# A change to a kernel

A Trainium2 kernel in raw Bass. Each change is traced through the code before it is run; then its result is given, and at the end why.

## The inputs

From the reference program:

~~~python
D_MODEL = 1024
BATCH = 1
SEQ = 1024
DEPTH = 1
HEAD_DIM = 64
D_MIX = D_MODEL
SSM_GROUP = 16
SSM_WIDTH = D_MIX // 4
SSM_GROUPS = SSM_WIDTH // SSM_GROUP
SSM_STATE = 64
DSA_HEADS = (D_MIX - SSM_WIDTH) // (2 * HEAD_DIM)
FOX_HEADS = DSA_HEADS
DSA_WIDTH = DSA_HEADS * HEAD_DIM
FOX_WIDTH = FOX_HEADS * HEAD_DIM
DSA_PATTERNS = ((128, 1), (512, 4), (2048, 16))
DSA_BLOCK = 128
FOX_BLOCK = 128
D_FF = ((8 * D_MODEL // 3 + 255) // 256) * 256
IN_SIZES = (SSM_WIDTH, 3 * DSA_WIDTH, 3 * FOX_WIDTH, FOX_HEADS)
N_IN = sum(IN_SIZES)
RMS_EPS = 1e-6
kernel_name = 'hybrid_s5_dilated_fox_block'
_drawn_inputs = setup_inputs
def setup_inputs(seed: int = 0) -> dict:
    key = jax.random.key(seed)
    ks = jax.random.split(key, 24)
    f32 = jnp.float32
    L, D, G, P, C = DEPTH, D_MODEL, SSM_GROUPS, SSM_STATE, SSM_GROUP
    def nrm(k, shape, scale):
        return jax.random.normal(k, shape, f32) * scale
    def gain(k, shape):
        return 1.0 + 0.02 * jax.random.normal(k, shape, f32)
    n_idx = jnp.arange(P, dtype=f32)
    return {
        'x': jax.random.normal(ks[0], (BATCH, SEQ, D), f32),
        'g_pre_mix': gain(ks[1], (L, D)),
        'w_in': nrm(ks[2], (L, D, N_IN), D ** -0.5),
        'b_f': 1.0 + 3.0 * jax.random.uniform(ks[3], (L, FOX_HEADS), f32),
        'ssm_log_dt': jax.random.uniform(ks[4], (L, G), f32, math.log(1e-3), math.log(1e-1)),
        'ssm_a_re': -0.5 + 0.01 * jax.random.normal(ks[5], (L, G, P), f32),
        'ssm_a_im': math.pi * n_idx + 0.01 * jax.random.normal(ks[6], (L, G, P), f32),
        'ssm_b_re': nrm(ks[7], (L, G, P, C), (2 * C) ** -0.5),
        'ssm_b_im': nrm(ks[8], (L, G, P, C), (2 * C) ** -0.5),
        'ssm_c_re': nrm(ks[9], (L, G, C, P), (2 * P) ** -0.5),
        'ssm_c_im': nrm(ks[10], (L, G, C, P), (2 * P) ** -0.5),
        'ssm_d': nrm(ks[11], (L, SSM_WIDTH), 1.0),
        'w_glu': nrm(ks[12], (L, SSM_WIDTH, SSM_WIDTH), SSM_WIDTH ** -0.5),
        'b_glu': nrm(ks[13], (L, SSM_WIDTH), 0.01),
        'g_mix': gain(ks[14], (L, D_MIX)),
        'w_out': nrm(ks[15], (L, D_MIX, D), D_MIX ** -0.5),
        'g_post_mix': gain(ks[16], (L, D)),
        'g_pre_ffn': gain(ks[17], (L, D)),
        'w_gate_up': nrm(ks[18], (L, D, 2 * D_FF), D ** -0.5),
        'w_down': nrm(ks[19], (L, D_FF, D), D_FF ** -0.5),
        'g_post_ffn': gain(ks[20], (L, D)),
    }
def setup_inputs(seed=0):
    import zlib
    import numpy as np
    out = dict(_drawn_inputs(seed))
    spreads = {}
    factors = {'ssm_a_re': 8.0,
     'ssm_b_re': 3.358,
     'ssm_b_im': 3.402,
     'ssm_c_re': 3.332,
     'ssm_c_im': 3.374,
     'b_glu': 8.0,
     'g_mix': 3.541,
     'g_post_mix': 3.493,
     'g_pre_ffn': 3.466,
     'g_post_ffn': 5.126}
    for name, (base, spread) in spreads.items():
        noise = np.random.default_rng([zlib.crc32(name.encode()), seed]).standard_normal(out[name].shape)
        drawn = base * np.exp(spread * noise) if base else spread * noise
        out[name] = __import__('jax').numpy.asarray(drawn.astype(out[name].dtype))
    for name, factor in factors.items():
        out[name] = (out[name] * factor).astype(out[name].dtype)
    return out
~~~

## The kernel

This version passes the check below. Parts that the changes do not touch are left out, as marked.

~~~python
import math
from contextlib import ExitStack
import numpy as np
import concourse.bass as bass
from concourse import mybir
P = 128
D = 1024
SEQ = 1024
KT = D // P
NT = SEQ // P
HALF = 512
DH = 64
NH = 6
SSM_W = 256
G, CH, ST = 16, 16, 64
# ... lines 16 to 18 left out
ATT_W = NH * DH
# ... lines 20 to 26 left out
MASKED = -1e30
QB = 2
UNITS = NT // QB
ORDER = (3, 0, 2, 1)
PLACE = tuple(ORDER.index(g) for g in range(UNITS))
LNC_W = SEQ - P + QB * P
PCS = UNITS * (UNITS + 1) // 2
PR_W = QB * QB * P * PCS
# ... lines 35 to 38 left out
class NormSemaphores:
    def __init__(self, sem, name):
        self.sums = sem(name + "_sums")
        self.mean = sem(name + "_mean")
        self.seed = sem(name + "_seed")
        self.rstd = sem(name + "_rstd")
class SquareSemaphores:
    def __init__(self, sem, name):
        self.sq = sem(name + "_sq")
        self.added = sem(name + "_added")
def block_kernel(nc, x_t, gains, w_uf, w_v, w_stream, w_last, s_par, s_bc, rows, w_glu, b_f,
# ... lines 50 to 53 left out
    with ctx:
        qk_dram = nc.dram_tensor("qk_scratch", (2, 4, NH // 2, P, SEQ), f32, kind="Internal").ap()
        v_dram = nc.dram_tensor("v_scratch", (2 * NH, P, NT, DH), f32, kind="Internal").ap()
# ... lines 57 to 59 left out
        def sem(name):
            return ctx.enter_context(nc.semaphore(name))
        def sem_list(name, n):
            return [sem(f"{name}{i}") for i in range(n)]
        par_in, bc_in, gains_in, bf_in, wg_in, row_in, lnc_in = (sem(n) for n in (
            "par_in", "bc_in", "gains_in", "bf_in", "wg_in", "row_in", "lnc_in"))
        ln_done = sem("ln_done")
        x_in, uf_in = sem_list("x_in", KT), sem_list("uf_in", KT // 2)
        ones_set, ident_set, ident2_set = sem("ones_set"), sem("ident_set"), sem("ident2_set")
        dve_chain, pool_chain, dve_waited = sem("dve_chain"), sem("pool_chain"), sem("dve_waited")
        w_loaded = sem_list("w_loaded", 2)
        w_high, w_split, mm_done, evacuated = (sem(n) for n in ("w_high", "w_split", "mm_done", "evacuated"))
        x_high, x_split, sq_x, sq_added, uf_high, uf_split, uf_mm, uf_copied, uf_scaled = (sem(n) for n in (
            "x_high", "x_split", "sq_x", "sq_added", "uf_high", "uf_split", "uf_mm", "uf_copied", "uf_scaled"))
        v_in, v_high_done, v_split, v_mm, v_scaled, v_out = (sem(n) for n in (
            "v_in", "v_high_done", "v_split", "v_mm", "v_scaled", "v_out"))
        f_mm, f_abs, f_exp, f_ln, f_cum, cum_out = (sem(n) for n in (
            "f_mm", "f_abs", "f_exp", "f_ln", "f_cum", "cum_out"))
        qk_high, qk_low, qk_out = sem("qk_high"), sem("qk_low"), sem_list("qk_out", 2)
        par_act, par_dve, powers, ut_mm, ut_out, mt_done, mb_mm, mb_out = (sem(n) for n in (
            "par_act", "par_dve", "powers", "ut_mm", "ut_out", "mt_done", "mb_mm", "mb_out"))
        d_done, e_done, kl_mm, kl_out, tz_zero, tz_in, x_mm, h_done, du_done, y_mm, y_sum = (sem(n) for n in (
            "d_done", "e_done", "kl_mm", "kl_out", "tz_zero", "tz_in", "x_mm", "h_done", "du_done", "y_mm", "y_sum"))
        gelu_done, gt_mm, gt_out, glu_mm, glu_sum, glu_sig, y_gated, y_ssm_sq = (sem(n) for n in (
            "gelu_done", "gt_mm", "gt_out", "glu_mm", "glu_sum", "glu_sig", "y_gated", "y_ssm_sq"))
        staged, values_in, fb_in = sem_list("staged", 2), sem_list("values_in", 2), sem("fb_in")
# ... lines 86 to 93 stand in the diff
            "zn", "x2_done", "h2_high", "h2_split", "x2_out", "x2_again"))
        silu_done, hf_done, hid_high, hid_low = (sem(n) for n in ("silu_done", "hf_done", "hid_high", "hid_low"))
        ze, out_done, out_done_pool, z_gained, out_stored = (sem(n) for n in (
            "ze", "out_done", "out_done_pool", "z_gained", "out_stored"))
        n1s_norm, n1_norm, nm_norm, no_norm, nf_norm, ne_norm = (NormSemaphores(sem, n) for n in (
            "n1s", "n1", "nm", "no", "nf", "ne"))
        zo_squares, h2_squares, ff_squares = (SquareSemaphores(sem, n) for n in ("zo", "h2", "ff"))
        def due(count):
            return not isinstance(count, int) or count > 0
        def sb(name, shape, dt=f32):
            return ctx.enter_context(nc.sbuf_tensor(name, shape, dt))
        def region(name, nbytes, *phases):
            out = {}
            for tensors in phases:
                with ExitStack() as phase:
                    for n, shape, dt in tensors:
                        out[n] = phase.enter_context(nc.sbuf_tensor(n, shape, dt))
            ctx.enter_context(nc.sbuf_tensor(name, [P, nbytes], mybir.dt.uint8))
            return out
        KB = 1024
        r1 = region("operand_region", 64 * KB,
                    [("op_hi", [P, KT, SEQ], f32r), ("op_lo", [P, KT, SEQ], f32r)],
                    [("sc", [P, QB, SEQ], f32), ("pr", [P, PR_W], f32), ("fb", [P, SEQ], f32),
                     ("ot", [P, 2, QB * P], f32), ("y_sq", [P, 2, NT, DH], f32),
                     ("y_sq_sum", [P, 2, NT, DH], f32)],
                    [("x2r", [P, KT, SEQ], f32), ("sq3", [P, 2, SEQ], f32), ("acc3", [P, SEQ], f32),
                     ("n3", [P, 2, SEQ], f32)])
        op_hi, op_lo = r1["op_hi"], r1["op_lo"]
        sc, pr, fb, ot, y_sq, y_sq_sum = (r1[n] for n in ("sc", "pr", "fb", "ot", "y_sq", "y_sq_sum"))
        r2 = region("hidden_region", 64 * KB,
                    [("ufh", [P, KT, UF], f32r), ("ufl", [P, KT, UF], f32r), ("uf_raw", [P, KT, UF], f32),
                     ("acc1", [P, SEQ], f32), ("vh", [P, 2, KT, VW], f32r), ("vl", [P, 2, KT, VW], f32r)],
                    [("dre", [P, NJ, TS + 1, CH], f32), ("dim", [P, NJ, TS + 1, CH], f32),
                     ("ere", [P, NJ, NC], f32), ("eim", [P, NJ, NC], f32), ("pt", [P, 2, NJ, (TS + 1) * CH], f32),
                     ("ut", [P, G, NC], f32),
# ... lines 129 to 136 stand in the diff
                    [("hid_hi", [P, 8, SEQ], f32r), ("hid_lo", [P, 8, SEQ], f32r)])
        ufh, ufl, vh, vl, uf_raw, acc1 = (r2[n] for n in ("ufh", "ufl", "vh", "vl", "uf_raw", "acc1"))
        dre, dim_, ere, eim, ut, tz, mt, mb, pt, wg, row = (r2[n] for n in
            ("dre", "dim", "ere", "eim", "ut", "tz", "mt", "mb", "pt", "wg", "row"))
        qa, ql, ks, vs, pth, ptl, vv, lnc = (r2[n] for n in ("qa", "ql", "ks", "vs", "pth", "ptl", "vv", "lnc"))
        x2, sq2, acc2, acc2b, n2, sq2b, nf_rstd = (r2[n] for n in (
            "x2", "sq2", "acc2", "acc2b", "n2", "sq2b", "nf_rstd"))
        hid_hi, hid_lo = r2["hid_hi"], r2["hid_lo"]
        r3 = region("sum_region", 32 * KB,
                    [("xt", [P, KT, SEQ], f32)],
                    [("vst", [P, NV, NT, VW], f32)],
                    [("hs", [P, 2, NJ, NC], f32), ("qk_hi", [P, 2, SEQ], f32r), ("qko", [P, 2, SEQ], f32),
                     ("yn", [P, TS, SSM_W], f32)],
                    [("skip_lo", [P, 16 * KB], mybir.dt.uint8), ("qk_lo", [P, 2, SEQ], f32r)],
                    [("skip_fz", [P, 24 * KB], mybir.dt.uint8), ("fz", [NH, 2, SEQ], f32)],
                    [("ya", [P, NT, 2 * NH, DH], f32)],
                    [("z", [P, KT, SEQ], f32)])
        xt, vst, hs, qk_hi, qk_lo, qko, yn, fz, ya, z = (r3[n] for n in
            ("xt", "vst", "hs", "qk_hi", "qk_lo", "qko", "yn", "fz", "ya", "z"))
        r4 = region("chunk_region", 16 * KB,
                    [("w_hi", [P, 2, KT, P], f32r), ("w_lo", [P, 2, KT, P], f32r)],
                    [("sq1", [P, 2, SEQ], f32), ("n1", [P, 2, SEQ], f32)])
        w_hi, w_lo, sq1, n1 = (r4[n] for n in ("w_hi", "w_lo", "sq1", "n1"))
        w_raw = sb("w_raw", [P, 2, KT, P])
        r5 = region("small_region", 4 * TS * UF + 64,
# ... lines 162 to 166 left out
        ident = sb("ident", [P, P])
        ident2 = sb("ident2", [P, DH])
        ident_b = sb("ident_b", [P, P], bf16)
        mask_b = sb("mask_b", [P, QB, QB * P], bf16)
# ... lines 171 to 179 left out
        nm = sb("nm", [P, UNITS, QB])
        den = sb("den", [P, UNITS, QB])
        rden = sb("rden", [P, 2, QB])
# ... lines 183 to 185 left out
        ps = ctx.enter_context(nc.psum_tensor("ps", [P, 8, HALF], f32))
# ... lines 187 to 190 left out
        GAIN_PRE, GAIN_MIX, GAIN_POST, GAIN_FFN_PRE, GAIN_FFN_POST = range(5)
# ... lines 192 to 202 left out
        def half(h):
            return slice(h * HALF, (h + 1) * HALF)
# ... lines 205 to 239 left out
        def split_low(e, c, m, j):
            e.wait_ge(w_high, c + 1)
            e.tensor_tensor(w_lo[:, j, :, :], w_raw[:, j, :, :], w_hi[:, j, :, :].bitcast(f32),
                            ALU.subtract).then_inc(w_split, 1)
# ... lines 244 to 275 left out
        def rsqrt_act(e, norm, y, v, count=1):
# ... lines 277 to 281 left out
            e.activation(y, y, ACT.Exp, scale=-0.5).then_inc(norm.seed, 1)
# ... lines 283 to 289 left out
        def _(sync):
# ... lines 291 to 305 left out
            for w in range(NV):
                sync.wait_ge(v_scaled, NT * (w + 1))
                for h in range(4):
                    sync.dma_start(v_dram[4 * w + h], vst[:, w, :, h * DH:(h + 1) * DH]).then_inc(v_out, 16)
# ... lines 310 to 322 left out
            def stage_values(i, j, hc):
                if due(hc - 1):
                    sync.wait_ge(values_low_done, hc - 1)
                sync.dma_start(vv[:, j, :, :], v_dram[i + NH * j]).then_inc(values_in[j], 16)
# ... lines 327 to 330 left out
            for c in range(4 * (NH // 2 - 1), C_OUT):
                qk_load(c, c % 2)
                if c == C_OUT - 1:
# ... lines 334 to 336 left out
                    sync.dma_start(lnc[:], lnc_dram).then_inc(lnc_in, 16)
# ... lines 338 to 346 left out
            sync.wait_ge(pv_done, 2 * NH * 10)
# ... lines 348 to 377 left out
            return ps[:, 4 + a, :].rearrange("p (g c) -> p g c", g=4)
        def group_at(a, b):
            return 2 * (4 * (a % 2) + b) + a // 2
        def bank_of(g):
            return 2 * (g % 2) + g // 8, g // 2 % 4
        BODY = [(j, g) for j in range(2) for g in ORDER]
        PIECES = [(j, g, b) for j, g in BODY for b in range(g + 1)]
        def piece(i, j, g, b):
            return i * (2 * PCS) + slot_of(j, g, b)
        def slot_of(j, g, b):
            return j * PCS + sum(f + 1 for f in ORDER[:PLACE[g]]) + b
        def unit(i, j, g):
            return i * (2 * UNITS) + (j * UNITS + PLACE[g])
        def shifted(seq, i, n, by, last):
            n += by
            if n >= len(seq):
                return None if last else (i + 1, *seq[n - len(seq)])
            return (i, *seq[n])
        def bodies(e, step):
            def body(i, first, last):
                for n, (j, g) in enumerate(BODY):
                    prev = (i, *BODY[n - 1]) if n else (None if first else (i - 1, *BODY[-1]))
                    on = [shifted(PIECES, i, slot_of(j, g, b), 2, last) for b in range(g + 1)]
                    step(i, j, g, shifted(BODY, i, n, 2, last), prev, on, last)
            body(0, True, False)
# ... lines 403 to 412 stand in the diff
            return ps[:, 6 + PLACE[g] % 2, QB * P + r * DH:QB * P + (r + 1) * DH]
        @block.scalar
        def _(act):
            act.wait_ge(ones_set, 1)
            act.activation(warm[:, 15:16], ones[:, 0:1], ACT.Copy)
            act.wait_ge(gains_in, 16)
            for k in range(KT):
                act.wait_ge(x_in[k], 16)
                act.activation(op_hi[:, k, :], xt[:, k, :], ACT.Copy,
                               scale=g_sb[:, GAIN_PRE, k:k + 1]).then_inc(x_high, 1)
                if k % 2 == 0:
                    act.wait_ge(uf_in[k // 2], 16)
                    act.activation(ufh[:, k:k + 2, :], uf_raw[:, k:k + 2, :], ACT.Copy).then_inc(uf_high, 1)
                if k >= 2:
                    act.wait_ge(sq_added, max(1, k - 2))
                act.activation(sq1[:, k % 2, :], xt[:, k, :], ACT.Square).then_inc(sq_x, 1)
                if k == 1:
                    act.wait_ge(par_in, 16)
                    act.activation(q(DT), q(LDT), ACT.Exp).then_inc(par_act, 1)
                if k == 2:
                    act.wait_ge(par_dve, 1)
                    act.activation(q(DEC), q(ARDT), ACT.Exp)
                    act.activation(q(RHO), q(ARDT), ACT.Exp, scale=float(TS)).then_inc(par_act, 1)
                if k == 4:
                    act.wait_ge(par_dve, 2)
                    act.activation(q(SN), q(RR), ACT.Sin)
                    act.activation(q(SH), q(RR), ACT.Sin, scale=0.5).then_inc(par_act, 1)
# ... lines 440 to 453 left out
            for w in range(NV):
                if w + 1 < NV:
                    v_high(w + 1)
                for m in range(NT):
# ... lines 458 to 463 left out
                    act.activation(vst[:, w, m, :], ps[:, 4 + m % 4, 0:VW], ACT.Copy,
                                   scale=rn[:, 0, m:m + 1]).then_inc(v_scaled, 1)
            act.wait_ge(f_abs, 1)
            act.activation(fz[:, 1, :], fz[:, 1, :], ACT.Exp).then_inc(f_exp, 1)
# ... lines 468 to 490 left out
                act.wait_ge(kl_mm, a + 1)
                ins = act.activation(kl[0:CH, group_at(a, 0):group_at(a, 3) + 1:2, :],
                                     ps[0:CH, 4 + a, :].rearrange("p (g c) -> p g c", g=4), ACT.Copy)
            ins.then_inc(kl_out, 1)
            steps(act, 4, 8, qk_step, peel=2)
            act.wait_ge(y_sum, 1)
            act.activation(yn[:], yn[:], ACT.Gelu_apprx_tanh).then_inc(gelu_done, 1)
            steps(act, 8, 10, qk_step, peel=2)
            for a in range(4):
                act.wait_ge(gt_mm, a + 1)
                ins = act.activation(gt[:, 4 * a:4 * a + 4, :], quarter(a), ACT.Copy)
            ins.then_inc(gt_out, 1)
            act.wait_ge(glu_sum, 1)
            act.activation(sg[:], sg[:], ACT.Sigmoid).then_inc(glu_sig, 1)
            steps(act, 10, 11, qk_step, peel=1)
            act.wait_ge(y_gated, 1)
            for t in range(TS):
                ins = act.activation(sg[:, t, :], yn[:, t, :], ACT.Square, accum_out=ssy[:, 0, t:t + 1])
            ins.then_inc(y_ssm_sq, 1)
            rsqrt_act(act, nm_norm, ssy[:, 2, 0:NT], ssy[:, 1, 0:NT])
            steps(act, 11, 12, qk_step, peel=1)
            qk_high_parts(11, 1)
            def exp_row(i, j, g, r):
                u = unit(i, j, g)
                if due(piece(i, j, g, 0) - (PCS - g - 1)):
                    act.wait_ge(pt_mm, piece(i, j, g, 0) - (PCS - g - 1))
# ... lines 517 to 530 stand in the diff
                    act.wait_ge(yt_mm, unit(i, j, g) - 1)
                act.wait_ge(pv_done, piece(i, j, g, g) + 1)
                act.activation(ot[:, PLACE[g] % 2, :], outputs_bank(g), ACT.Copy).then_inc(ot_done, 1)
            def act_unit(i, j, g, ahead_, prev, on, last):
                if prev:
                    ot_copy(*prev)
                for b in range(max(g + 1, 2)):
                    if b < len(on) and on[b]:
                        pt_high(*on[b])
                    if b < QB and ahead_:
                        exp_row(*ahead_, b)
            for g in ORDER[:2]:
                for r in range(QB):
                    exp_row(0, 0, g, r)
            for n in range(2):
                pt_high(0, *PIECES[n])
            bodies(act, act_unit)
            ot_copy(NH - 1, *BODY[-1])
            def mix_high_part(n):
                k, h = MIX[n]
                act.wait_ge(mix_mm, n + 1)
                act.activation(mix_view(op_hi, k, h), mix_bank(k, n), ACT.Copy,
                               scale=g_sb[:, GAIN_MIX, k:k + 1]).then_inc(mix_high, 1)
            rsqrt_act(act, nm_norm, ssy[:, 2, NT:3 * NT], ssy[:, 1, NT:3 * NT], 2)
            for n in range(4):
                mix_high_part(n)
            act.wait_ge(nm_norm.rstd, 2)
            for h in range(2):
                for m in range(4 * h, 4 * h + 4):
                    part = ya_flat[:, m, ATT_W:2 * ATT_W]
                    ins = act.activation(part, part, ACT.Copy, scale=ssy[:, 2, 2 * NT + m:2 * NT + m + 1])
# ... lines 562 to 569 left out
            def residual_high(h, k):
                n = h * KT + k
                act.wait_ge(x2_done, n + 1)
                act.activation(op_hi[:, k, half(h)], x2[:, k, half(h)], ACT.Copy,
                               scale=g_sb[:, GAIN_FFN_PRE, k:k + 1]).then_inc(h2_high, 1)
# ... lines 575 to 636 left out
            for k in range(OUT_DVE, KT):
                act.activation(z[:, k, half(1)], z[:, k, half(1)], ACT.Copy,
                               scale=g_sb[:, GAIN_FFN_POST, k:k + 1]).then_inc(z_gained, 1)
        @block.vector
        def _(dve):
# ... lines 642 to 646 left out
            def tt(out, a, b, op):
                return dve.tensor_tensor(out, a, b, op)
            def cmul(o_re, o_im, a_re, a_im, b_re, b_im, t1, t2):
                tt(t1, a_re, b_re, ALU.mult)
                link(tt(t2, a_im, b_im, ALU.mult))
                link(tt(o_re, t1, t2, ALU.subtract))
# ... lines 653 to 660 left out
            def reduced_angle():
# ... lines 662 to 664 left out
                link(dve.tensor_scalar(q(KR), q(KR), magic, None, ALU.subtract))
# ... lines 666 to 673 left out
            def coefficient():
# ... lines 675 to 690 left out
                link(tt(q(CI), q(CI), q(TA), ALU.subtract))
# ... lines 692 to 699 left out
            def abar_powers():
# ... lines 701 to 705 left out
                while n < TS:
                    hi = slice(n + 1, 2 * n + 1)
                    lo = slice(1, n + 1)
# ... lines 709 to 729 left out
            for k in range(KT):
                dve.wait_ge(x_high, k + 1)
                dve.scalar_tensor_tensor(out=op_lo[:, k, :], in0=xt[:, k, :], scalar=g_sb[:, GAIN_PRE, k:k + 1],
                                         in1=op_hi[:, k, :].bitcast(f32), op0=ALU.mult,
                                         op1=ALU.subtract).then_inc(x_split, 1)
                if k % 2 == 0:
                    dve.wait_ge(uf_high, k // 2 + 1)
                    tt(ufl[:, k:k + 2, :], uf_raw[:, k:k + 2, :], ufh[:, k:k + 2, :].bitcast(f32),
                       ALU.subtract).then_inc(uf_split, 1)
                if k in between:
                    between[k]()
            def v_low(w):
                dve.wait_ge(v_high_done, w + 1)
                tt(vl[:, w % 2, :, :], v_raw, vh[:, w % 2, :, :].bitcast(f32), ALU.subtract).then_inc(v_split, 1)
# ... lines 744 to 773 left out
            def evacuate_qk(c, m, j):
                if due(m * 32):
                    dve.wait_ge(qk_out[j], m * 32)
                for h in range(2):
                    dve.wait_ge(mm_done, c * 2 + (h + 1))
                    dve.scalar_tensor_tensor(out=qko[:, j, half(h)], in0=ps[:, 2 * j + h, :],
                                             scalar=DH ** -0.5 if j == 0 else 1.0, in1=rb[:, half(h)],
# ... lines 781 to 789 left out
            link(tt(m_re, u1, u2, ALU.subtract))
# ... lines 791 to 799 left out
            link(tt(fz[:, 1, :], fz[:, 1, :], fz[:, 0, :], ALU.subtract))
# ... lines 801 to 814 left out
            link(tt(z_im, t1, t2, ALU.subtract))
# ... lines 816 to 823 left out
            dve.memset(hs[:, :, :, 0:1], 0.0)
            cut = slice(0, NC - 1)
            cmul(hs[:, 0, :, 1:NC], hs[:, 1, :, 1:NC], ss[:, 0, :, cut], ss[:, 1, :, cut],
                 ere[:, :, cut], eim[:, :, cut], t1[:, :, cut], t2[:, :, cut])
            dve.tensor_copy(q(TC), q(T1)).then_inc(h_done, 1)
            evacuate_qk(5, 2, 1)
            steps(dve, 6, 8, qk_step)
            dve.wait_ge(y_mm, 1)
            dve.wait_ge(du_done, 1)
            for g in range(G):
                a, b = bank_of(g)
                y = ps[:, 4 + a, b * P:(b + 1) * P].rearrange("p (t o) -> p t o", t=TS)
                ins = tt(yn[:, :, g * CH:(g + 1) * CH], y, ug[:, g], ALU.add)
            ins.then_inc(y_sum, 1)
            steps(dve, 8, 10, qk_step, peel=2)
            dve.wait_ge(glu_mm, 1)
            tt(sg[:], ps[:, 4:8, :].rearrange("p b (t n) -> p (b t) n", t=2),
               row[:, 1:2, :].to_broadcast((P, TS, SSM_W)), ALU.add).then_inc(glu_sum, 1)
            dve.wait_ge(glu_sig, 1)
            tt(yn[:], yn[:], sg[:], ALU.mult).then_inc(y_gated, 1)
            qk_step(10, 5, 0, 10)
            dve.wait_ge(y_ssm_sq, 1)
            rsqrt_in(dve, nm_norm, ssy[:, 1, 0:NT], ssy[:, 0, 0:NT], SSM_W)
            ahead(split_low, dve, 11, 5, 1)
            rsqrt_out(dve, link, nm_norm, ssy[:, 2, 0:NT], ssy[:, 1, 0:NT], ssy[:, 3, 0:NT])
# ... lines 849 to 854 stand in the diff
                if due(hc * PCS - PCS):
                    dve.wait_ge(pv_done, hc * PCS - PCS)
# ... lines 857 to 863 stand in the diff
                if j == 0:
                    off = SEQ - P - P * (QB * g + r)
                    bias = lnc[:, off:off + w]
                else:
                    dve.wait_ge(fb_in, i * 16 + 16)
                    bias = fb[:, 0:w]
                dve.wait_ge(lnc_in, 16)
                dve.sem_inc(dve_waited, 1)
                scores = ps[:, 2 * r:2 * r + 2, :].rearrange("p b n -> p (b n)")
                dve.tensor_tensor_reduce(out=sc[:, r, 0:w], in0=scores[:, 0:w], in1=bias,
                                         scale=-1.0, scalar=3e38, op0=ALU.add, op1=ALU.min,
                                         accum_out=nm[:, g, r:r + 1]).then_inc(row_max_done, 1)
# ... lines 876 to 883 stand in the diff
            def y_unit(i, j, g):
                u = unit(i, j, g)
                dve.wait_ge(yt_mm, u + 1)
                dve.wait_ge(rden_done, u + 1)
                tt(ya[:, QB * g:QB * (g + 1), i + NH * j, :],
                   ps[:, 6 + PLACE[g] % 2, QB * P:QB * P + QB * DH].rearrange("p (r d) -> p r d", r=QB),
                   rden[:, PLACE[g] % 2, :].unsqueeze(2).to_broadcast((P, QB, DH)), ALU.mult).then_inc(y_done, 1)
            def dve_unit(i, j, g, ahead_, prev, on, last):
                if prev:
                    sum_inverse(*prev)
                for b in range(max(g + 1, 2)):
                    if b < QB and ahead_:
                        row_max(*ahead_, b)
                    if b < len(on) and on[b]:
                        pt_low(*on[b])
                    if b == 1 and prev:
                        y_unit(*prev)
                if g == ORDER[0] and not (last and j == 1):
                    values_high(*((i, 1) if j == 0 else (i + 1, 0)))
            values_high(0, 0)
            for g in ORDER[:2]:
                for r in range(QB):
                    row_max(0, 0, g, r)
            for n in range(2):
                pt_low(0, *PIECES[n])
# ... lines 909 to 915 left out
            dve.wait_ge(y_done, 2 * NH * UNITS)
# ... lines 917 to 921 left out
            def mix_low_part(n):
                k, h = MIX[n]
                dve.wait_ge(mix_high, n + 1)
                dve.scalar_tensor_tensor(out=mix_view(op_lo, k, h), in0=mix_bank(k, n),
                                         scalar=g_sb[:, GAIN_MIX, k:k + 1], in1=mix_view(op_hi, k, h).bitcast(f32),
                                         op0=ALU.mult, op1=ALU.subtract).then_inc(mix_split, 1)
            rsqrt_out(dve, link, nm_norm, ssy[:, 2, NT:3 * NT], ssy[:, 1, NT:3 * NT], ssy[:, 3, NT:3 * NT], 2)
            dve.wait_ge(nm_norm.rstd, 2)
            for h in range(2):
                m = slice(4 * h, 4 * h + 4)
# ... lines 932 to 955 left out
            def residual_low(n):
                h, k = n // KT, n % KT
                dve.wait_ge(h2_high, n + 1)
                dve.scalar_tensor_tensor(out=op_lo[:, k, half(h)], in0=x2[:, k, half(h)],
                                         scalar=g_sb[:, GAIN_FFN_PRE, k:k + 1],
                                         in1=op_hi[:, k, half(h)].bitcast(f32), op0=ALU.mult,
                                         op1=ALU.subtract).then_inc(h2_split, 1)
# ... lines 963 to 989 left out
            def gate_or_up(c, m, j, h, count, scale):
                dve.wait_ge(mm_done, count)
                tt((tg if j == 0 else hf)[:, half(h)], ps[:, 2 * j + h, :], scale, ALU.mult).then_inc(evacuated, 1)
# ... lines 993 to 1067 left out
        def _(pool):
# ... lines 1069 to 1073 left out
            def tt(out, a, b, op):
                return pool.tensor_tensor(out, a, b, op)
            pool.memset(ident_b[:], 0.0)
            pool.memset(mask_b[:], 0.0)
            pool.memset(ident2[:], 0.0)
            link(pool.memset(ident[:], 0.0))
            for b in range(2):
                pool.affine_select(out=ident2[:], in_=ident2[:], compare_op=ALU.not_equal, fill=1.0, base=-DH * b,
                                   pattern=[[-1, DH]], channel_multiplier=1).then_inc(ident2_set, 1)
                pool.wait_ge(ident2_set, b + 1)
            for t in (ident, ident_b):
                pool.affine_select(out=t[:], in_=t[:], compare_op=ALU.not_equal, fill=1.0, base=0,
                                   pattern=[[-1, P]], channel_multiplier=1)
            pool.affine_select(out=mask_b[:], in_=mask_b[:], compare_op=ALU.is_ge, fill=MASKED, base=0,
                               pattern=[[P, QB], [-1, QB * P]], channel_multiplier=1).then_inc(ident_set, 1)
# ... lines 1089 to 1106 left out
            link(tt(dre[:].rearrange("p j l o -> p (j l o)"), pt[:, 0].rearrange("p j n -> p (j n)"),
                    pt[:, 1].rearrange("p j n -> p (j n)"), ALU.subtract))
# ... lines 1109 to 1118 left out
            for b in range(7):
                n = 1 << b
                lo, hi = slice(0, n), slice(n, 2 * n)
# ... lines 1122 to 1128 left out
                tt(ere[:, :, hi], s1, s2, ALU.subtract)
# ... lines 1130 to 1140 left out
            def qk_low_parts(c, j):
                pool.wait_ge(qk_high, c + 1)
                tt(qk_lo[:, j, :], qko[:, j, :], qk_hi[:, j, :].bitcast(f32), ALU.subtract).then_inc(qk_low, 1)
# ... lines 1144 to 1152 left out
            with pool.Fori(0, 3) as i:
                for j in range(2):
                    qk_low_parts(i * 2 + (3 + j), 1 - j)
            qk_low_parts(9, 1)
            def head_squares(i, j):
                hc = i * 2 + j
                pool.wait_ge(y_done, hc * UNITS + UNITS)
                if due(hc * 2):
                    pool.wait_ge(y_att_sq, hc * 2)
                pool.wait_ge(gains_in, 16)
                y = ya[:, :, i + NH * j, :]
                tt(y_sq[:, j], y, y, ALU.mult).then_inc(y_att_sq, 1)
                pool.wait_ge(y_att_sq, hc * 2 + 1)
                tt(y_sq_sum[:, j], y_sq_sum[:, j], y_sq[:, j], ALU.add).then_inc(y_att_sq, 1)
            def stage(i, j):
                hc = i * 2 + j
                if due(hc * NT - NT):
                    pool.wait_ge(qk_done, hc * NT - NT)
                for out, part, kind in ((qa[0:DH], 0, 0), (qa[DH:P], 0, 0), (ks[0:DH], 0, 1), (ks[DH:P], 1, 1),
                                        (ql[0:DH], 1, 0)):
                    pool.dma_start(out[:, j, :], qk_heads[part, 2 * j + kind, i]).then_inc(staged[j], 16)
            def values_low(i, j):
                pool.wait_ge(values_high_done, i * 2 + (j + 1))
                tt(vs[:, j, :, DH:P], vv[:, j, :, :], vs[:, j, :, 0:DH].bitcast(f32),
                   ALU.subtract).then_inc(values_low_done, 1)
            for j in range(2):
                pool.wait_ge(qk_out[j], 2 * 16 * 2)
            pool.wait_ge(y_ssm_sq, 1)
            for j in range(2):
                stage(0, j)
                qk_low_parts(10 + j, j)
            values_low(0, 0)
            pool.wait_ge(mm_done, 2 * C_OUT)
            link(pool.memset(y_sq_sum[:], 0.0))
            values_low(0, 1)
            for j in range(2):
                pool.wait_ge(qk_out[j], 2 * 16 * NH)
            stage(1, 0)
            with pool.Fori(1, NH - 1) as i:
                for j in range(2):
                    values_low(i, j)
                    head_squares(i - 1, j)
                    stage(*((i, 1) if j == 0 else (i + 1, 0)))
            values_low(NH - 1, 0)
            head_squares(NH - 2, 0)
            stage(NH - 1, 1)
            values_low(NH - 1, 1)
            head_squares(NH - 2, 1)
            head_squares(NH - 1, 0)
            def add_squares(squares, acc, sq, h, k):
                count = h * (KT - 1) + k
                pool.wait_ge(squares.sq, h * KT + k + 1)
                if count > 1:
                    pool.wait_ge(squares.added, count - 1)
                a = sq[:, 0, half(h)] if k == 1 else acc[:, half(h)]
                tt(acc[:, half(h)], a, sq[:, k % 2, half(h)], ALU.add).then_inc(squares.added, 1)
# ... lines 1209 to 1226 left out
            for p_, n in enumerate(PARTS):
                f0 = sum(PARTS[:p_])
                with pool.Fori(0, n) as i:
                    for h in range(2):
                        pool.wait_ge(hid_high, i * 2 + (2 * f0 + h + 1))
                        pool.wait_ge(x2_out, 16 * 2)
                        tt(hid_lo[:, i, half(h)], hf[:, half(h)], hid_hi[:, i, half(h)].bitcast(f32),
                           ALU.subtract).then_inc(hid_low, 1)
# ... lines 1235 to 1244 left out
        def _(pe):
# ... lines 1246 to 1269 left out
            for w in range(NV):
                pe.wait_ge(v_split, w + 1)
                for m in range(NT):
# ... lines 1273 to 1282 left out
                    tok = slice(m * P, (m + 1) * P)
# ... lines 1284 to 1291 left out
            for s in range(TS):
                last = pe.transpose(ps[0:NH, 2 + s // 4, (s % 4) * P:(s % 4 + 1) * P], fl[:, s, :], ident[:])
            last.then_inc(f_mm, 1)
            pe.wait_ge(v_scaled, NV * NT)
            for a in range(4):
                for b in range(4):
                    g = 4 * a + b
                    last = pe.transpose(ps[:, 4 + a, b * P:(b + 1) * P],
                                        ug[:, g, :, :].rearrange("p t c -> p (t c)"), ident[:])
# ... lines 1301 to 1308 left out
            for a in range(4):
                for b in range(4):
                    last = pe.transpose(ps[:, 4 + a, b * P:(b + 1) * P], mt[:, a // 2, 4 * (a % 2) + b, :], ident[:])
# ... lines 1312 to 1314 left out
            for a in range(4):
                for b in range(4):
                    g = group_at(a, b)
                    r, j = slice(ST * (g % 2), ST * (g % 2 + 1)), g // 2
# ... lines 1319 to 1323 left out
            for r in range(2):
                for g in range(G):
                    j, rows_ = g // 2, slice(ST * (g % 2), ST * (g % 2 + 1))
                    last = pe.matmul(ps[rows_, 4 + 2 * r + j // 4, (j % 4) * NC:(j % 4 + 1) * NC],
                                     mb[:, r, j, rows_], ut[:, g, :], start=True, stop=True)
            last.then_inc(x_mm, 1)
            steps(pe, 4, 8, qk_step)
            pe.wait_ge(h_done, 1)
            pe.wait_ge(tz_in, 16 * TS)
            for g in range(G):
                j, r = g // 2, slice(ST * (g % 2), ST * (g % 2 + 1))
                a, b = bank_of(g)
                out = ps[:, 4 + a, b * P:(b + 1) * P]
                pe.matmul(out, ut[:, g, :], tz[:, g, :], start=True, stop=False)
                pe.matmul(out, hs[r, 0, j, :], dre[r, j, 1:TS + 1, :], start=False, stop=False)
                last = pe.matmul(out, hs[r, 1, j, :], dim_[r, j, 1:TS + 1, :], start=False, stop=True)
            last.then_inc(y_mm, 1)
            steps(pe, 8, 10, qk_step)
            pe.wait_ge(gelu_done, 1)
            for a in range(4):
                for b in range(4):
                    t, k = (4 * a + b) // 2, (4 * a + b) % 2
                    last = pe.transpose(ps[:, 4 + a, b * P:(b + 1) * P], yn[:, t, k * P:(k + 1) * P], ident[:])
                last.then_inc(gt_mm, 1)
            pe.wait_ge(gt_out, 1)
            pe.wait_ge(wg_in, 16)
            for t in range(TS):
                for k in range(2):
                    last = pe.matmul(ps[:, 4 + t // 2, (t % 2) * SSM_W:(t % 2 + 1) * SSM_W], gt[:, 2 * t + k, :],
                                     wg[:, k, :], start=k == 0, stop=k == 1)
            last.then_inc(glu_mm, 1)
            steps(pe, 10, 12, qk_step)
# ... lines 1356 to 1362 stand in the diff
                    pe.wait_ge(row_max_done, u * 2 + (r - 1))
                qs = slice((QB * g + r) * P, (QB * g + r + 1) * P)
                for b in range(-(-w // HALF)):
                    n = min(HALF, w - b * HALF)
# ... lines 1367 to 1375 stand in the diff
                pc, slot = piece(i, j, g, b), slot_of(j, g, b)
                if b == 0:
# ... lines 1378 to 1387 stand in the diff
                if b == 0:
                    if due(unit(i, j, g) - 1):
                        pe.wait_ge(y_done, unit(i, j, g) - 1)
                    if g == ORDER[0]:
# ... lines 1392 to 1400 stand in the diff
                pe.wait_ge(ot_done, unit(i, j, g) + 1)
                for r in range(QB):
                    last = pe.matmul(y_bank(g, r), ot[:, PLACE[g] % 2, r * P:(r + 1) * P], ident2[:], start=True, stop=True)
                last.then_inc(yt_mm, 1)
            def pe_unit(i, j, g, ahead_, prev, on, last):
                for b in range(max(g + 1, QB)):
                    if b < QB and ahead_:
                        scores(*ahead_, b)
                    if b <= g and on[b]:
                        transposed(*on[b])
                    if b <= g:
# ... lines 1412 to 1417 stand in the diff
            for n in range(2):
                transposed(0, *PIECES[n])
            bodies(pe, pe_unit)
            y_back(NH - 1, *BODY[-1])
            def mix_transposed(n):
                k, h = MIX[n]
                if due(n - 3):
                    pe.wait_ge(mix_split, n - 3)
                for a in range(4):
                    m = 4 * h + a
                    if k < SSM_W // P:
                        src = yn[:, m, k * P:(k + 1) * P]
                    else:
                        src = ya_flat[:, m, (k - 2) * P:(k - 1) * P]
                    last = pe.transpose(ps[:, 4 + n % 4, a * P:(a + 1) * P], src, ident[:])
                last.then_inc(mix_mm, 1)
            pe.wait_ge(y_scaled, 1)
            pe.wait_ge(y_done, 2 * NH * UNITS)
            for n in range(4):
                mix_transposed(n)
            pe.wait_ge(y_scaled, 2)
            pe.wait_ge(fox_scaled, 1)
            for n in range(4, MIX_FIRST):
                mix_transposed(n)
            pe.wait_ge(mix_split, MIX_FIRST)
# ... lines 1443 to 1488 left out
            for p_, n in enumerate(PARTS[:-1]):
# ... lines 1490 to 1520 left out
def chunks(a, width):
    r, c = a.shape
    return a.reshape(r // P, P, c // width, width).transpose(2, 1, 0, 3)
def layout(x, g_pre_mix, w_in, b_f, ssm_log_dt, ssm_a_re, ssm_a_im, ssm_b_re, ssm_b_im, ssm_c_re, ssm_c_im,
# ... lines 1525 to 1527 left out
    cols = {}
    for kind in ("dsa", "fox"):
        for part in "qkv":
            cols[kind + part] = w[:, o:o + ATT_W]
            o += ATT_W
    forget = w[:, o:o + NH]
    qk = [chunks(cols[n], P) for n in ("dsaq", "dsak", "foxq", "foxk")]
# ... lines 1535 to 1537 left out
    for p_, n in enumerate(PARTS):
# ... lines 1539 to 1547 left out
    lag = np.arange(P)[:, None] - (np.arange(LNC_W)[None, :] - (SEQ - P))
    count = sum(((lag >= 0) & (lag <= w_) & (lag % d == 0)).astype(np.int64) for w_, d in ((128, 1), (512, 4), (2048, 16)))
    lnc = np.where(count > 0, np.log(np.maximum(count, 1)), MASKED).astype(np.float32)
    return {
# ... lines 1552 to 1554 left out
        "w_v": chunks(np.concatenate([cols["dsav"], cols["foxv"]], axis=1), VW),
# ... lines 1556 to 1563 left out
        "lnc_dram": lnc,
# ... lines 1565 to 1576 left out
~~~

## The check

Each version is built for the chip and then run in the instruction-level simulator with its race detector on. The run must end, and the outputs must be finite and agree with the reference within bounds. A version can fail by a data race, a semaphore race, a deadlock, NaN or inf, wrong values, a read of memory that it has not written, or a refusal by the build. The simulator fills memory that was never written with NaN and refuses most reads of bytes that still belong to an earlier tile.

## Change 1, to the kernel above

~~~diff
--- before.py
+++ after.py
@@ -86,8 +86,8 @@
         values_high_done, values_low_done, qk_done, row_max_done, exp_done, pt_mm, pt_high_done, pt_low_done = (
             sem(n) for n in ("values_high_done", "values_low_done", "qk_done", "row_max_done", "exp_done", "pt_mm",
                              "pt_high_done", "pt_low_done"))
-        pv_done, ot_done, yt_mm, rden_done, y_done = (sem(n) for n in (
-            "pv_done", "ot_done", "yt_mm", "rden_done", "y_done"))
+        pv_done, ot_done, yt_mm, rden_done, y_done, ql_zeroed = (sem(n) for n in (
+            "pv_done", "ot_done", "yt_mm", "rden_done", "y_done", "ql_zeroed"))
         y_att_sq, y_scaled, fox_scaled, mix_mm, mix_high, mix_split = (sem(n) for n in (
             "y_att_sq", "y_scaled", "fox_scaled", "mix_mm", "mix_high", "mix_split"))
         zn, x2_done, h2_high, h2_split, x2_out, x2_again = (sem(n) for n in (
@@ -129,8 +129,8 @@
                      ("tz", [P, G, P], f32), ("mt", [P, 2, NJ, P], f32), ("mb", [P, 2, NJ, P], f32),
                      ("wg", [P, 2, SSM_W], f32), ("row", [P, 2, SSM_W], f32)],
                     [("qa", [P, 2, SEQ], f32r), ("ql", [P, 2, SEQ], f32r), ("ks", [P, 2, SEQ], f32r),
-                     ("vs", [P, 2, NT, P], f32r), ("pth", [P, 4, 2, QB * P], f32r),
-                     ("ptl", [P, 4, 2, QB * P], f32r), ("vv", [P, 2, NT, DH], f32), ("lnc", [P, LNC_W], f32)],
+                     ("vs", [P, 2, NT, P], f32r), ("pth", [P, 4, 2 * QB * P], f32r),
+                     ("ptl", [P, 4, 2 * QB * P], f32r), ("vv", [P, 2, NT, DH], f32), ("lnc", [P, LNC_W], f32)],
                     [("x2", [P, KT, SEQ], f32), ("sq2", [P, 2, SEQ], f32), ("acc2", [P, SEQ], f32),
                      ("acc2b", [P, SEQ], f32), ("n2", [P, 2, SEQ], f32), ("sq2b", [P, 2, HALF], f32),
                      ("nf_rstd", [P, HALF], f32)],
@@ -403,10 +403,15 @@
             with e.Fori(1, NH - 1) as i:
                 body(i, False, False)
             body(NH - 1, False, True)
+        def width(g, r):
+            return (QB * g + r + 1) * P
         def probs(g, r):
-            w = (g + 1) * QB * P
-            at = QB * QB * P * g * (g + 1) // 2 + r * w
-            return pr[:, at:at + w]
+            at = QB * QB * P * g * (g + 1) // 2 + r * (g + 1) * QB * P
+            return pr[:, at:at + width(g, r)]
+        def parts_of(g, b):
+            return [(a, r) for a in range(2) for r in range(QB) if b < g or r >= a]
+        def kept(tile, g, b):
+            return tile[:, 0:len(parts_of(g, b)) * P]
         def outputs_bank(g):
             return ps[:, 6 + PLACE[g] % 2, 0:QB * P]
         def y_bank(g, r):
@@ -517,14 +522,14 @@
                 if due(u - 3):
                     act.wait_ge(y_done, u - 3)
                 act.wait_ge(row_max_done, u * 2 + (r + 1))
-                act.activation(probs(g, r), sc[:, r, 0:(g + 1) * QB * P], ACT.Exp, scale=-1.0,
+                act.activation(probs(g, r), sc[:, r, 0:width(g, r)], ACT.Exp, scale=-1.0,
                                bias=nm[:, g, r:r + 1], accum_out=den[:, g, r:r + 1]).then_inc(exp_done, 1)
             def pt_high(i, j, g, b):
                 pc, slot = piece(i, j, g, b), slot_of(j, g, b)
                 if due(pc - 3):
                     act.wait_ge(pv_done, pc - 3)
                 act.wait_ge(pt_mm, pc + 1)
-                act.activation(pth[:, slot % 4, :, :], ps[:, 4 + slot % 2, :].rearrange("p (b n) -> p b n", b=2),
+                act.activation(kept(pth[:, slot % 4, :], g, b), kept(ps[:, 4 + slot % 2, :], g, b),
                                ACT.Copy).then_inc(pt_high_done, 1)
             def ot_copy(i, j, g):
                 if due(unit(i, j, g) - 1):
@@ -849,6 +854,7 @@
             dve.wait_ge(nm_norm.rstd, 1)
             tt(yn[:], yn[:], ssy[:, 2, 0:NT].unsqueeze(2).to_broadcast((P, TS, SSM_W)),
                ALU.mult).then_inc(y_scaled, 1)
+            dve.memset(ql[DH:P].bitcast(f32), 0.0).then_inc(ql_zeroed, 1)
             evacuate_qk(11, 5, 1)
             def values_high(i, j):
                 hc = i * 2 + j
@@ -857,7 +863,7 @@
                 dve.wait_ge(values_in[j], i * 16 + 16)
                 dve.tensor_copy(vs[:, j, :, 0:DH], vv[:, j, :, :]).then_inc(values_high_done, 1)
             def row_max(i, j, g, r):
-                u, w = unit(i, j, g), (g + 1) * QB * P
+                u, w = unit(i, j, g), width(g, r)
                 dve.wait_ge(qk_done, u * 2 + (r + 1))
                 if due(u * 2 + (r - 1)):
                     dve.wait_ge(exp_done, u * 2 + (r - 1))
@@ -876,8 +882,8 @@
             def pt_low(i, j, g, b):
                 pc, slot = piece(i, j, g, b), slot_of(j, g, b)
                 dve.wait_ge(pt_high_done, pc + 1)
-                tt(ptl[:, slot % 4, :, :], ps[:, 4 + slot % 2, :].rearrange("p (b n) -> p b n", b=2),
-                   pth[:, slot % 4, :, :].bitcast(f32), ALU.subtract).then_inc(pt_low_done, 1)
+                tt(kept(ptl[:, slot % 4, :], g, b), kept(ps[:, 4 + slot % 2, :], g, b),
+                   kept(pth[:, slot % 4, :], g, b).bitcast(f32), ALU.subtract).then_inc(pt_low_done, 1)
             def sum_inverse(i, j, g):
                 dve.wait_ge(exp_done, unit(i, j, g) * 2 + 2)
                 dve.reciprocal(rden[:, PLACE[g] % 2, :], den[:, g, :]).then_inc(rden_done, 1)
@@ -1356,7 +1362,7 @@
             pe.wait_ge(glu_sum, 1)
             pe.wait_ge(evacuated, 2 * C_OUT)
             def scores(i, j, g, r):
-                u, w = unit(i, j, g), (g + 1) * QB * P
+                u, w = unit(i, j, g), width(g, r)
                 if g == ORDER[0] and r == 0:
                     pe.wait_ge(staged[j], i * 80 + 80)
                 if due(u * 2 + (r - 1)):
@@ -1367,9 +1373,9 @@
                     out, key = ps[:, 2 * r + b, 0:n], slice(b * HALF, b * HALF + n)
                     masked = j == 1 and b == (w - 1) // HALF
                     pe.matmul(out, qa[:, j, qs], ks[:, j, key], start=True, stop=False)
-                    last = pe.matmul(out, ql[0:DH, j, qs], ks[0:DH, j, key], start=False, stop=not masked)
+                    last = pe.matmul(out, ql[:, j, qs], ks[:, j, key], start=False, stop=not masked)
                     if masked:
-                        last = pe.matmul(ps[:, 2 * r + b, n - QB * P:n], ident_b[:], mask_b[:, r, :],
+                        last = pe.matmul(ps[:, 2 * r + b, n - P:n], ident_b[:], mask_b[:, 0, 0:P],
                                          start=False, stop=True)
                 last.then_inc(qk_done, 1)
             def transposed(i, j, g, b):
@@ -1378,10 +1384,9 @@
                     pe.wait_ge(exp_done, unit(i, j, g) * 2 + 2)
                 if due(pc - 1):
                     pe.wait_ge(pt_low_done, pc - 1)
-                for a in range(2):
-                    for r in range(QB):
-                        last = pe.transpose(ps[:, 4 + slot % 2, (a * QB + r) * P:(a * QB + r + 1) * P],
-                                            probs(g, r)[:, (2 * b + a) * P:(2 * b + a + 1) * P], ident[:])
+                for n, (a, r) in enumerate(parts_of(g, b)):
+                    last = pe.transpose(ps[:, 4 + slot % 2, n * P:(n + 1) * P],
+                                        probs(g, r)[:, (2 * b + a) * P:(2 * b + a + 1) * P], ident[:])
                 last.then_inc(pt_mm, 1)
             def outputs(i, j, g, b):
                 slot = slot_of(j, g, b)
@@ -1392,9 +1397,11 @@
                         pe.wait_ge(values_low_done, i * 2 + (j + 1))
                 pe.wait_ge(pt_low_done, piece(i, j, g, b) + 1)
                 for a in range(2):
-                    pe.matmul(outputs_bank(g), vs[:, j, 2 * b + a, :], pth[:, slot % 4, a, :],
-                              start=b == 0 and a == 0, stop=False)
-                    last = pe.matmul(outputs_bank(g), vs[:, j, 2 * b + a, :], ptl[:, slot % 4, a, :], start=False,
+                    rows_ = [r for a_, r in parts_of(g, b) if a_ == a]
+                    out = outputs_bank(g)[:, rows_[0] * P:QB * P]
+                    cols = slice(a * QB * P, (a * QB + len(rows_)) * P)
+                    pe.matmul(out, vs[:, j, 2 * b + a, :], pth[:, slot % 4, cols], start=b == 0 and a == 0, stop=False)
+                    last = pe.matmul(out, vs[:, j, 2 * b + a, :], ptl[:, slot % 4, cols], start=False,
                                      stop=b == g and a == 1)
                 last.then_inc(pv_done, 1)
             def y_back(i, j, g):
@@ -1412,6 +1419,7 @@
                         outputs(i, j, g, b)
                     if b == min(g, 1) and prev:
                         y_back(*prev)
+            pe.wait_ge(ql_zeroed, 1)
             for g in ORDER[:2]:
                 for r in range(QB):
                     scores(0, 0, g, r)
~~~

### Trace

1. The hunks in order.
- Semaphore `ql_zeroed` is added.
- `pth` and `ptl` go from `[P, 4, 2, QB * P]` to `[P, 4, 2 * QB * P]`, with the same bytes.
- `width(g, r)`, `parts_of` and `kept` are added, and `probs` is cut to `width`.
- `exp_row` and `pt_high` use the cut widths.
- DVE gains a memset of `ql[DH:P]`.
- `row_max` and `pt_low` are cut.
- `scores` is cut, its second matmul contracts over 128 rows, and its mask covers 128 columns.
- `transposed` packs the kept blocks.
- `outputs` narrows the a=1 matmul on the diagonal piece.
- PE waits on `ql_zeroed` before its first scores.

2. Widths. `width` gives (2g+r+1)·128: g=0 gives 128 and 256, g=2 gives 640 and 768, g=3 gives 896 and 1024. Query tile 2g+r needs keys 0 through its own tile, which is exactly this width. The dropped tile for r=0 lies wholly in the future. Under the old code it held the mask or `MASKED` bias (lag < 0 in `lnc`), so its exponential was zero. `den` therefore keeps its value.

3. Does the `lnc` slice stay inside? `off = SEQ - P - P * (QB * g + r)` and off+w = 896 − 128(2g+r) + 128(2g+r+1) = 1024, below LNC_W = 1152. The lag at the last tile's column c is p − c, the causal diagonal. `fb[:, 0:w]` is at most 1024 wide.

4. Score chunks. For w=128, b=0 and n=128. For w=640, b=0 has n=512 and b=1 has n=128. For w=896, the second n is 384. `masked` holds for b == (w-1)//512, that is 0, 1 and 1. The mask lands on columns `n - P:n`: 0:128, 0:128 and 256:384, the diagonal tile each time.

`mask_b[:, 0, 0:P]` was filled by `pattern=[[P, QB], [-1, QB * P]]` with channel multiplier 1. At r=0 it keeps p − c ≥ 0 and otherwise holds MASKED. That is right for both r, since the last tile is now always the diagonal one. Each chunk's first matmul has `start=True` over 0:n, so `row_max` reads only written columns.

5. Is the wider second matmul right in value? `qa` holds q_hi in both halves and `ks` holds k_hi over k_lo. `ql[0:DH]` holds q_lo. With `ql[DH:P]` zero, rows 64–127 add 0·k_lo, which is 0 because `ks[DH:P]` is staged: the five copies give the 80 waited for by `staged[j]`. The stationary and moving operands both start at partition 0 with 128 rows, like the `qa` matmul beside it.

6. Who last used the bytes of `ql[DH:P]`? `qa` takes 2·1024·4 = 8192 bytes, so `ql` is 8192–16384 in hidden_region. In the state phase (NJ=8, TS=8, CH=16, NC=128), `dre` and `dim` are 4608 bytes each, ending at 9216. `ere` ends at 13312 and `eim` at 17408. The memset therefore covers the tail of `dim`, all of `ere` and most of `eim`.

- `dim_` is read by PE in the y matmuls, whose last one does `last.then_inc(y_mm, 1)`. PE matmuls complete in program order, as the Trainium skill's TensorE page states. DVE has passed `dve.wait_ge(y_mm, 1)` well before the memset.
- `ere` and `eim` are read by DVE's `cmul` into `hs`. Its `h_done` releases PE's y matmuls, so `y_mm` follows it too.
- The GpSimd builders of these tensors precede those reads. Their waits are in left-out lines that the change does not alter.

No printed consumer of these bytes remains after `y_scaled`.

7. Does anything later overwrite the zeros? `stage` writes `ql[0:DH]` only, on partitions 0–63, disjoint from the memset's 64–127 even when they overlap in time. Its `out[:, j, :]` never names rows 64–127 of `ql`. The next owner of the bytes is `x2`, after attention. One fill therefore serves all heads and both j.

8. Is the fill ordered and legal? DVE does `.then_inc(ql_zeroed, 1)` on the memset itself, so the increment fires on completion. PE's `pe.wait_ge(ql_zeroed, 1)` stands before the first `scores`. The semaphore has one increment and one threshold. The memset is an SBUF write from partition 64 through an fp32 view, four bytes per element; zero has the same bits in either format. Whether the build objects to an fp32 producer under an f32r operand is not settled by the Trainium skill, and this remains a small doubt. No cycle appears: the memset has no wait and precedes `evacuate_qk(11, 5, 1)`, which PE already needs through `evacuated`.

9. `probs` offsets. The base and r stride are unchanged and only the end is cut. For g=3, at = 512·6 + r·1024, so r=0 occupies 3072–3968 and r=1 4096–5120. PR_W = 4·128·10 = 5120. The unwritten block 3968–4096 must as a rule not be read. In `transposed`, `parts_of(3, 3)` is (0,0), (0,1), (1,1). Block 2b+a = 7 is taken only for r=1, whose width is 1024. For b<3 the largest index is 5, inside 896. Nothing stale is read.

10. Packed pieces. With b<g there are four parts, 512 columns. With b=g there are three, 384 columns, with (1,1) third at 256:384. `pt_high` and `pt_low` both take `kept`, 0:384, of bank 4+slot%2 and the same range of the slot. Transposes write 0:384 of that bank, so reads match writes. The ACT and DVE order through `pt_high_done` and the PE release through `pt_low_done` are untouched; one increment per piece remains.

11. `outputs` on the diagonal. a=0: rows_ = [0, 1], out 0:256, cols 0:256. a=1: rows_ = [1], out 128:256, cols 256:384, the (1,1) block. Off the diagonal, a=1 uses cols 256:512 and out 0:256. For g=0 the first and only piece has `start` at a=0 over all 256 columns, so both rows are written before a=1 accumulates. Operand widths agree: 256 with 256, 128 with 128.

12. Does it matter that the matmul with the final `stop` leaves out output columns 0:128? The matmul with the final `stop` now writes only 128:256. The PSUM page says `last_mm` behaves as flag 0, and that hardware allows a synchronised read of a partial sum. `ot_copy` waits `pv_done` for the whole piece, so the values are complete.

13. Counts: per row one `qk_done`, `row_max_done` and `exp_done`; per piece one `pt_mm`, `pt_high_done`, `pt_low_done` and `pv_done`. All are as before, so every threshold in `due(...)` keeps its meaning. Printed semaphores come to about 154 with the new one. The local names `rows_`, `cols` and `n` are set inside their own functions.

14. Weighing: indices, masks, packing and accumulation close. The riskiest new access is the memset over the bytes of `dim`, `ere` and `eim`; `dve.wait_ge(y_mm, 1)` closes it on the reader side, and `pe.wait_ge(ql_zeroed, 1)` on the consumer side. The residue is the fp32 view under an f32r operand and the left-out lines. The forecast is that this version passes.

Verdict before the run: it passes the check (chance of passing: 88 in 100).

### Result

The version passed the check. It also gave the right result on a Trainium2 chip.

## Why change 1 passed

A near version failed with a data race:

~~~text
RaceCondition: Serialization hazard (Pool instruction with Q7 core 4 writing SBUF partitions 64-79 then Pool instruction with Q7 core 0 writing SBUF partitions 64-79): the earlier instruction is Pool instruction #135 and engine Pool is only synchronized with Pool instructions through #134 when the current instruction issues; two Q7 cores both reading, or both writing, the same 16 SBUF partitions at the same time can corrupt data and hang the Pool engine (seen on trn2 hardware). Make the Pool engine wait for the earlier instruction's completion before it issues the current one.
Earlier instruction:
[cut]
~~~

From that version to this one:

~~~diff
--- before.py
+++ after.py
@@ -855,4 +855,5 @@
             tt(yn[:], yn[:], ssy[:, 2, 0:NT].unsqueeze(2).to_broadcast((P, TS, SSM_W)),
                ALU.mult).then_inc(y_scaled, 1)
+            dve.memset(ql[DH:P].bitcast(f32), 0.0).then_inc(ql_zeroed, 1)
             evacuate_qk(11, 5, 1)
             def values_high(i, j):
@@ -1184,5 +1185,4 @@
                 pool.wait_ge(qk_out[j], 2 * 16 * 2)
             pool.wait_ge(y_ssm_sq, 1)
-            pool.memset(ql[DH:P].bitcast(f32), 0.0).then_inc(ql_zeroed, 1)
             for j in range(2):
                 stage(0, j)
~~~

The added zero fill is the delicate spot. The widened `pe.matmul(out, ql[:, j, qs], ks[:, j, key], ...)` needs zeros in `ql[DH:P]`, on bytes earlier held by `dim`, `ere` and `eim`. The fill stands on DVE after `dve.wait_ge(y_mm, 1)`, which follows the last matmul reading `dim_`. `ere` and `eim` feed DVE's `cmul`, whose `h_done` precedes those matmuls. `pe.wait_ge(ql_zeroed, 1)` orders PE's reads, and `stage` later writes only `ql[0:DH]`.

The near version differs only in the fill's engine and place: `pool.memset(ql[DH:P]...)` after `pool.wait_ge(y_ssm_sq, 1)`. Its operand starts at partition 64, so Q7 core 0 wrote partitions 64-79. An earlier Pool instruction, #135, had core 4 on them, and Pool was synchronized only through #134. The message does not name #135; likely it is the subtraction of `qk_low_parts(9, 1)`, which starts at partition 0 and is the last Pool compute printed before the fill. By the message, the waits on `qk_out[j]` and `y_ssm_sq` do not cover #135.

The deciding rule comes from the message: two cores may not write the same 16 partitions without a completion wait. The GPSIMD page agrees that consecutive Pool instructions are no barrier between cores. On DVE no Q7 core takes part. The chip run was right.

The trace in hindsight. The forecast was right. Steps 6 to 8 decided it: `y_mm` protects the old readers, `ql_zeroed` the new ones, and `stage` leaves rows 64–127 alone. Recounted: `ql` spans bytes 8192–16384, `pr` ends at element 5120, and the semaphores come to 154.

Step 6 rested on left-out waits for the GpSimd builders. Step 8's doubt about an fp32 view under an f32r operand is settled by the pass for this memset alone: the build accepted it. The trace did not remark that the fill's engine matters: here the fill from partition 64 is safe on DVE, after `dve.wait_ge(y_mm, 1)`, but not on Pool without a wait or an explicit drain for the completion of #135.

To carry over. When a fill of part of the partitions is added, check its engine: on Pool, an operand starting at partition 64 maps cores differently from one starting at 0, so the fill needs a wait or an explicit drain for the completion of earlier Pool instructions that write those partitions from another start.
